# A change to a kernel

A Trainium2 kernel in raw Bass. Each change is traced through the code before it is run; then its result is given, and at the end why.

## The inputs

From the reference program:

~~~python
D_MODEL = 2048
BATCH = 1
SEQ = 256
DEPTH = 1
GRID_W = 64
CTX_LEN = 256
MIX_WIDTH = D_MODEL
ATT_WIDTH = MIX_WIDTH // 2
RWKV_WIDTH = MIX_WIDTH - ATT_WIDTH
ATT_HEAD_DIM = 128
N_Q_HEADS = ATT_WIDTH // ATT_HEAD_DIM
N_KV_HEADS = 2
GQA_GROUP = N_Q_HEADS // N_KV_HEADS
KV_WIDTH = N_KV_HEADS * ATT_HEAD_DIM
WINDOW = 128
BLOCK = 128
ROPE_BASE = 10000.0
RWKV_HEAD_DIM = 64
N_RWKV_HEADS = RWKV_WIDTH // RWKV_HEAD_DIM
LORA_W = 64
LORA_A = 64
LORA_G = 128
N_DIR = 2
ATT_IN = ATT_WIDTH + 2 * KV_WIDTH
RWKV_IN = 3 * RWKV_WIDTH + N_DIR * (LORA_W + LORA_A) + LORA_G
IN_WIDTH = ATT_IN + RWKV_IN
D_FF = 4 * D_MODEL
N_MOD = 6
NORM_EPS = 1e-6
GN_EPS = 64e-5
kernel_name = 'hybrid_swa_rwkv7_diffusion_block'
_drawn_inputs = setup_inputs
def setup_inputs(seed: int = 0) -> dict:
    key = jax.random.key(seed)
    ks = jax.random.split(key, 32)
    L, D, R = DEPTH, D_MODEL, RWKV_WIDTH
    f32 = jnp.float32
    def nrm(k, shape, scale):
        return jax.random.normal(k, shape, f32) * scale
    def gain(k, shape):
        return 1.0 + nrm(k, shape, 0.02)
    return {
        'x': nrm(ks[0], (BATCH, SEQ, D), 1.0),
        'c': nrm(ks[1], (BATCH, D), 1.0),
        'ctx': nrm(ks[2], (BATCH, CTX_LEN, D), 1.0),
        'c_ctx': nrm(ks[3], (D,), 1.0),
        'w_ada': nrm(ks[4], (L, D, N_MOD * D), D ** -0.5),
        'b_ada': nrm(ks[5], (L, N_MOD * D), 0.01),
        'g_pre_mix': gain(ks[6], (L, D)),
        'g_post_mix': gain(ks[7], (L, D)),
        'g_pre_mlp': gain(ks[8], (L, D)),
        'g_post_mlp': gain(ks[9], (L, D)),
        'w_in': nrm(ks[10], (L, D, IN_WIDTH), D ** -0.5),
        'attn_sink': nrm(ks[11], (L, N_Q_HEADS), 0.5),
        'rwkv_mu_prev': jax.random.uniform(ks[12], (L, RWKV_IN), f32, 0.0, 0.5),
        'rwkv_mu_next': jax.random.uniform(ks[13], (L, RWKV_IN), f32, 0.0, 0.5),
        'rwkv_w0': nrm(ks[14], (L, N_DIR, R), 0.5),
        'rwkv_w2': nrm(ks[15], (L, N_DIR, LORA_W, R), 0.5 * LORA_W ** -0.5),
        'rwkv_a0': nrm(ks[16], (L, N_DIR, R), 0.5),
        'rwkv_a2': nrm(ks[17], (L, N_DIR, LORA_A, R), 0.5 * LORA_A ** -0.5),
        'rwkv_g2': nrm(ks[18], (L, LORA_G, R), LORA_G ** -0.5),
        'rwkv_k_k': 0.85 + nrm(ks[19], (L, R), 0.05),
        'rwkv_k_a': 1.0 + nrm(ks[20], (L, R), 0.05),
        'rwkv_r_k': nrm(ks[21], (L, N_RWKV_HEADS, RWKV_HEAD_DIM), 0.1),
        'rwkv_ln_w': gain(ks[22], (L, R)),
        'rwkv_ln_b': nrm(ks[23], (L, R), 0.01),
        'w_out': nrm(ks[24], (L, D, D), D ** -0.5),
        'w_mlp_in': nrm(ks[25], (L, D, D_FF), D ** -0.5),
        'w_mlp_out': nrm(ks[26], (L, D_FF, D), D_FF ** -0.5),
    }
def setup_inputs(seed=0):
    import zlib
    import numpy as np
    out = dict(_drawn_inputs(seed))
    spreads = {}
    factors = {'b_ada': 3.135,
     'g_pre_mix': 3.761,
     'g_post_mix': 4.946,
     'g_pre_mlp': 19.216,
     'g_post_mlp': 60.556,
     'attn_sink': 8.0,
     'rwkv_ln_w': 113.61,
     'rwkv_ln_b': 200.0,
     'rwkv_k_k': 4.992}
    for name, (base, spread) in spreads.items():
        noise = np.random.default_rng([zlib.crc32(name.encode()), seed]).standard_normal(out[name].shape)
        drawn = base * np.exp(spread * noise) if base else spread * noise
        out[name] = jnp.asarray(drawn.astype(out[name].dtype))
    for name, factor in factors.items():
        out[name] = (out[name] * factor).astype(out[name].dtype)
    return out
~~~

## The kernel

This version passes the check below. Parts that the changes do not touch are left out, as marked.

~~~python
from contextlib import ExitStack
import numpy as np
import concourse.bass as bass
from concourse import mybir
F32 = mybir.dt.float32
F32R = mybir.dt.float32r
ALU = mybir.AluOpType
ACT = mybir.ActivationFunctionType
AX = mybir.AxisListType
P = 128
D = 2048
KT = D // P
SEQ, CTX = 256, 256
TOK = CTX + SEQ
NQ, NKV, HD = 8, 2, 128
GQ = NQ // NKV
# ... lines 17 to 21 left out
L = 64
NCH = TOK // L
HC = NCH // 2
# ... lines 25 to 75 left out
        self.eng, self.sem, self.base, self.n = eng, sem, 0, 0
# ... lines 77 to 87 left out
def build_program(nc, x, c, ctx_tok, c_ctx, w_ada, b_ada, g_pre_mix, g_post_mix, g_pre_mlp, g_post_mlp,
# ... lines 89 to 91 left out
    with stack:
        sem = lambda name: stack.enter_context(nc.semaphore(name))
        PS = [stack.enter_context(nc.psum_tensor(f"bank{b}", [P, 512], F32)) for b in range(8)]
# ... lines 95 to 192 left out
        zz = [ga.place(f"zz{d}", [P, NCH, P]) for d in range(2)]
        assert ga.at >= ta.at
        bda = [ga.place(f"bda{d}", [P, NCH, P]) for d in range(2)]
        bdk = [ga.place(f"bdk{d}", [P, NCH, P]) for d in range(2)]
        bdb = [ga.place(f"bdb{d}", [P, NCH, P]) for d in range(2)]
        aak = [ga.place(f"aak{d}", [P, NCH, P]) for d in range(2)]
# ... lines 199 to 202 left out
        vt = gh.place("vt", [P, NCH, P])
# ... lines 204 to 218 left out
        S_ = [gh.place(f"S{d}", [P, P]) for d in range(2)]
        U_ = [gh.place(f"U{d}", [P, P]) for d in range(2)]
        P_ = [gh.place(f"P{d}", [P, P]) for d in range(2)]
# ... lines 222 to 255 left out
        e_zero, e_bias, e_acc, e_red, e_gt = (sem("gate_zeroed"), sem("gate_bias_landed"), sem("gate_block_added"),
                                              sem("gate_partitions_summed"), sem("gate2_ready"))
        prm_T, prm_done = sem("params_transposed"), sem("params_in_columns")
        silu_sig, silu_done = sem("silu_sigmoid"), sem("silu_ready")
        row_out, row_T, mod_done = sem("mod_row_out"), sem("mod_transposed"), sem("mod_in_columns")
        ss_done, sq_done, xhat_done = sem("squares_summed"), sem("root_done"), sem("tokens_normed")
        xT_done, hm_done, hh_done, hl_done = sem("tokens_transposed"), sem("modulated"), sem("h_high"), sem("h_low")
        whi_ready, wlo_ready, w_used = sem("weights_high"), sem("weights_low"), sem("weights_used")
        ctx_out, rot_out = sem("context_kv_out"), sem("latent_qkv_out")
        kT_done, kT_out = sem("k_transposed"), sem("kT_out")
        slab_base, slab_done = sem("slab_base"), sem("slab_shifted")
        dve_s, act_s, pool_s = sem("vector_chain"), sem("scalar_chain"), sem("gpsimd_chain")
        a_qh, a_qT, a_qTo, a_sc, a_lg = sem("q_head_copied"), sem("q_transposed"), sem("qT_out"), sem("scores_done"), sem("negmax_ready")
        a_ex, a_pr, a_pT, a_pTo, a_o, a_oo = sem("exps_done"), sem("probs_ready"), sem("probs_transposed"), sem("pT_out"), sem("att_product"), sem("att_out")
        g_w, g_pc, g_kq, g_nr, g_rt, g_kk = sem("lora_landed"), sem("tile_params"), sem("k_squares"), sem("k_norms"), sem("k_roots"), sem("kk_ready")
        g_lo, g_sg, g_cum, g_ex, g_gg = sem("lora_products"), sem("sigmoids"), sem("decay_sums"), sem("decay_exps"), sem("gate_out")
        g_sa, g_bb, g_bd, g_ba = sem("rates_by_k"), sem("block_b_ready"), sem("operands_ready"), sem("block_a_ready")
        g_vb, g_am, g_ae, g_tr, g_to = sem("v_blocks"), sem("chunk_products"), sem("chunk_masked"), sem("tilde_transposed"), sem("tilde_out")
# ... lines 274 to 280 stand in the diff
        r_yb, r_bo, r_gg, r_mu, r_sq, r_bm, r_var, r_vt, r_sd, ft_done = (
            sem("y_out"), sem("bonus_ready"), sem("gate_kept"), sem("y_means"), sem("y_squares"), sem("means_read"),
            sem("y_variances"), sem("y_var_eps"), sem("y_roots"), sem("tile_done"))
        ft_init = sem("zero_blocks")
        t_lora = sem("lora_inputs")
        d_mh, d_ml = sem("mix_high"), sem("mix_low")
        hl_pool = sem("h_low_odd")
        d_out, d_ss, d_rt, d_xh = sem("out_evacuated"), sem("out_squares"), sem("out_roots"), sem("x1_normed")
        d_gp, d_dg, d_gm, d_gt, d_x, d_x1 = sem("gpost_landed"), sem("gate_diag"), sem("gate_rows"), sem("gate_ready"), sem("x_again"), sem("x1_ready")
        d_tr, d_hm, d_hh, d_hl = sem("x1_transposed"), sem("x1_modulated"), sem("h2_high"), sem("h2_low")
        e_re, e_ff = sem("mlp_relu"), sem("mlp_squared")
        f_fh, f_fl = sem("ff_high"), sem("ff_low")
        o_out, o_ss, o_rt, o_fin, o_st = (sem("mlp_evacuated"), sem("mlp_squares"), sem("mlp_root"), sem("result_ready"),
                                          sem("result_stored"))
        a_rc = sem("sums_inverted")
        pe_go, pool_go = sem("tensor_goes_on"), sem("gpsimd_goes_on")
        x_var, r_yc = sem("token_variances"), sem("y_centred")
        def chunk(d, n):
            return n if d == 0 else HC * (n // HC) + HC - 1 - n % HC
        DVE_LINKS = 21
        LBANK = (4, 6, 0, 1)
# ... lines 302 to 364 left out
        def _(pool):
# ... lines 366 to 391 left out
            for t in (*bda, *bdk, *bdb, vbd):
# ... lines 393 to 413 left out
            def turn(i, prep):
                if prep:
# ... lines 416 to 418 left out
                for d in range(2):
                    pool.wait_ge(g_bd, 2 * i + d + 1)
                    for h, hs in enumerate(halves):
                        copy(bda[d][hs, :, hs], ar[d][hs, :, 0:L], g_ba, 6 * i + 3 * d + h + 1)
                    copy(rch[d][:, :, :], ar[d][:, HC:NCH, L:P], g_ba, 6 * i + 3 * d + 3)
                if prep:
# ... lines 425 to 447 left out
        def _(act):
# ... lines 449 to 478 left out
            for b in range(8):
                A(modrow[:, b * 512:(b + 1) * 512], PS[b][0:2, :], ACT.Copy).then_inc(row_out, 1)
            for kt in range(KT):
# ... lines 482 to 484 left out
                A(hth[:, kt, :], hmod[:, kt % 4, :], ACT.Copy).then_inc(hh_done, 1)
            def high(m, i=0, n=SLOT):
# ... lines 487 to 493 left out
                A(whi[s][:, 0:n], raw[s][:, 0:n], ACT.Copy).then_inc(whi_ready, 1)
# ... lines 495 to 501 left out
            for t in range(2):
                A(ktk[:, t, :], PS[t][:, 0:256], ACT.Copy).then_inc(ctx_out, 1)
                A(vtk[:, t, :], PS[t][:, 256:512], ACT.Copy).then_inc(ctx_out, 1)
            def base(q, i, dst, mu, last=False):
                if not last:
# ... lines 507 to 511 left out
                A(dst, PS[q % 2][:, 0:n], ACT.Copy, scale=mu).then_inc(slab_base, 1)
# ... lines 513 to 524 left out
            for j in range(2):
                e = 2 * (turns - 1) + j
                base(q0 + j + 2 * (turns - 1), 0, s_kv[:, e, :], mu0[:, T_K + e:T_K + e + 1], last=j == 1)
            act.wait_ge(m_acc, M_GROUPS * KT)
            for g in range(NKV):
                act.wait_ge(kT_done, g + 1)
                A(ktr[:, g, :], PS[g][:, :], ACT.Copy).then_inc(kT_out, 1)
            act.wait_ge(s_sink, 16)
            def queries_out(h):
                act.wait_ge(a_qT, h + 2)
                A(qT[:, :, :].rearrange("p a n -> p (a n)"), PS[2][:, 0:256], ACT.Copy, scale=float(HD) ** -0.5).then_inc(a_qTo, 1)
# ... lines 536 to 541 left out
            def head(h, j, ahead=3):
                for t in range(2):
                    act.wait_ge(a_pT, 2 * h + t + 1)
                    A(pT[:, t, :], PS[5 + t][:, :], ACT.Copy).then_inc(a_pTo, 1)
# ... lines 546 to 550 left out
                A(mixt[:, bass.ds(h, 1), :].rearrange("p a n -> p (a n)"), PS[7][:, 0:SEQ], ACT.Copy).then_inc(a_oo, 1)
# ... lines 552 to 562 left out
            def prep_square(t):
                act.wait_ge(g_pc, t + 1)
                if not fresh(t):
                    act.wait_ge(g_cum, 2 * t)
                A(sgt[0][:, :], s_kv[:, bass.ds(t, 1), :].rearrange("p a n -> p (a n)"), ACT.Square, scale=pc[:, C_KK:C_KK + 1]).then_inc(g_kq, 1)
            def prep_root(t):
                act.wait_ge(g_nr, t + 1)
                if not fresh(t):
                    act.wait_ge(g_kb, 2 * t)
                A(kd[0][:, :], PS[2][:, :], ACT.Sqrt).then_inc(g_rt, 1)
            def prep_sigmoid(t, k):
                act.wait_ge(g_lo, 5 * t + k + 1)
                if k == 2 and not fresh(t):
                    act.wait_ge(g_bb, 4 * t)
                A((sgt, sat)[k // 2][k % 2][:, :], PS[(5, 7, 2, 5)[k]][:, :], ACT.Sigmoid, bias=pc[:, C_W0 + k:C_W0 + k + 1]).then_inc(g_sg, 1)
            def prep_exp(t, d):
                act.wait_ge(g_cum, 2 * t + d + 1)
                if not fresh(t):
                    act.wait_ge(g_el, 2 * t)
                o = 1 - d
                A(ep[d][:, :, o:o + L], cum[d][:, :].rearrange("p (c t) -> p c t", t=L), ACT.Exp, scale=-DECAY).then_inc(g_ex, 1)
                act.wait_ge(g_ex, 4 * t + 2 * d + 1)
                A(cum[d][:, :], cum[d][:, :], ACT.Exp, scale=DECAY).then_inc(g_ex, 1)
            def prep_gate(t):
                act.wait_ge(g_lo, 5 * t + 5)
# ... lines 588 to 595 stand in the diff
                    act.wait_ge(c_so, 2 * (NCH - 1) * i)
                act.wait_ge(g_ex, 4 * i + 4)
                for d in range(2):
                    A(elast[d][:, :], ep[d][:, :, L if d == 0 else 0], ACT.Copy).then_inc(g_el, 1)
                for q, (d, k, g) in enumerate(TURNED):
                    act.wait_ge(g_tr, 10 * i + q + 1)
                    A((bkt, bbt)[k][d][:, HC * g:HC * g + HC, :], PS[4 + q % 2 * 2][:, :], ACT.Copy).then_inc(g_to, 1)
                for g in range(2):
                    act.wait_ge(g_tr, 10 * i + 9 + g)
                    A(vt[:, HC * g:HC * g + HC, :], PS[4 + 2 * g][:, :], ACT.Copy).then_inc(g_to, 1)
                if prep:
                    prep_square(i + 1)
                for l in range(LEVELS):
                    for s, (d, g) in enumerate(STREAMS):
                        act.wait_ge(g_xt, 4 * LEVELS * i + 4 * l + s + 1)
                        A(bdk[d][:, HC * g:HC * g + HC, :], PS[LBANK[s]][:, :], ACT.Copy).then_inc(g_xo, 1)
                    if prep:
                        for step in PREP.get(l, ()):
                            step(i + 1)
                act.wait_ge(g_el, 2 * i + 2)
                for n in range(NCH):
                    for d in range(2):
# ... lines 618 to 624 stand in the diff
                            A(Se[d][:, :], S_[d][:, :], ACT.Copy, scale=elast[d][:, ck:ck + 1]).then_inc(c_se, 1)
                    if read and n == 1:
                        read_square(i - 1)
                    if read and n == 3:
                        read_root(i - 1)
                    if n == 5:
                        move(i)
            def move(i):
                if not fresh(i):
                    act.wait_ge(ft_done, i)
                act.wait_ge(r_bo, i + 1)
                act.wait_ge(r_gg, i + 1)
                A(yb[:, 1, :], bonus[:, :], ACT.Copy).then_inc(r_mv, 1)
                A(gg[:, :], ggh[:, :], ACT.Copy).then_inc(r_mv, 1)
            def read_square(r):
                act.wait_ge(r_yc, r + 1)
                A(yq[:, 0, :], yb[:, 0, :], ACT.Square).then_inc(r_sq, 1)
            def read_root(r):
                act.wait_ge(r_vt, r + 1)
                A(yq[:, 0, :], yq[:, 1, :], ACT.Sqrt).then_inc(r_sd, 1)
            prep_square(0)
            for n in range(NCH):
                for step in PREP.get(n, ()):
# ... lines 648 to 652 left out
            def mix_high(t):
                A(h2h[:, 4 * t:4 * t + 4, :], mixt[:, 4 * t:4 * t + 4, :], ACT.Copy).then_inc(d_mh, 1)
# ... lines 655 to 687 left out
            for kt in range(KT):
                act.wait_ge(d_hm, kt + 1)
                A(h2h[:, kt, :], hm2[:, kt % 4, :], ACT.Copy).then_inc(d_hh, 1)
# ... lines 691 to 698 left out
            def hidden(i, j):
                act.wait_ge(w_used, 2 * i + (M_MO + j - 1))
                A(fsh[j][:, :], ffh[:, bass.ds(2 * i + j, 1), :].rearrange("p a n -> p (a n)"), ACT.Copy).then_inc(f_fh, 1)
# ... lines 702 to 718 left out
        def _(dve):
            ch = Chain(dve, dve_s)
            TT, TS, STT = nc.vector.tensor_tensor, nc.vector.tensor_scalar, nc.vector.scalar_tensor_tensor
# ... lines 722 to 820 left out
            def shift(q, i, dst, tile, last=False, between=lambda: None):
                if not last:
# ... lines 823 to 855 left out
            for j in range(2):
                e = 2 * (turns - 1) + j
                shift(q0 + e, 0, s_kv[:, e, :], T_K + e, last=j == 1, between=lambda: mods(turns - 1, j))
# ... lines 859 to 900 left out
            def prep_params(t):
                if not fresh(t):
                    dve.wait_ge(g_sg, 4 * t)
                nc.vector.tensor_copy(pc[:, 0:9], prm[:, P_FT:P_FT + 9 * FT].rearrange("p (v f) -> p v f", f=FT)[:, :, bass.ds(t, 1)]
                                      .rearrange("p v a -> p (v a)")).then_inc(g_pc, 1)
                dve.wait_ge(g_pc, t + 1)
                ch.link(TS(pc[:, 9:10], pc[:, C_KA:C_KA + 1], -1.0, 1.0, ALU.mult, ALU.add))
            def prep_inverse_norms(t):
# ... lines 909 to 911 left out
            def prep_unit_keys(t):
                STT(out=kk[:, :], in0=keys_of(t), scalar=pc[:, C_KK:C_KK + 1], in1=kd[0][:, :], op0=ALU.mult, op1=ALU.mult).then_inc(g_kk, 1)
                dve.wait_ge(g_kk, t + 1)
            def prep_sums(t, d):
                dve.wait_ge(g_sg, 4 * t + d + 1)
                if not fresh(t):
                    dve.wait_ge(g_bb, 4 * t)
                step = 1 if d == 0 else -1
                nc.vector.tensor_tensor_scan(cum[d][:, ::step], rst[d][:, ::step], sgt[d][:, ::step], 0.0, ALU.mult, ALU.add
                                             ).then_inc(g_cum, 1)
            def prep_rates(t, d):
                dve.wait_ge(g_sg, 4 * t + d + 3)
                ch.link(TS(kd[d][:, :], sat[d][:, :], pc[:, C_KA:C_KA + 1], pc[:, 9:10], ALU.mult, ALU.add))
                TT(sat[d][:, :], sat[d][:, :], kk[:, :], ALU.mult).then_inc(g_sa, 1)
                ch.link(TT(kd[d][:, :], kd[d][:, :], keys_of(t), ALU.mult))
            def prep_key_blocks(t, d):
                dve.wait_ge(g_ex, 4 * t + 2 * d + 2)
                if not fresh(t):
                    dve.wait_ge(g_tm, 4 * LEVELS * t)
                for hs in halves:
                    last = TT(bdk[d][hs, :, hs], c3(kd[d][hs, :]), c3(cum[d][hs, :]), ALU.mult)
                last.then_inc(g_kb, 1)
                if d == 1:
                    ch.link(TT(kb[:, :], kd[0][:, CTX:TOK], kd[1][:, CTX:TOK], ALU.add))
            def prep_reads(t, d):
                dve.wait_ge(g_ex, 4 * t + 2 * d + 1)
                if not fresh(t):
                    dve.wait_ge(g_ba, 6 * t)
                TT(ar[d][:, HC:NCH, L:P], c3(flat(s_r, t)), ep[d][:, HC:NCH, 1 - d:1 - d + L], ALU.mult)
# ... lines 941 to 949 stand in the diff
            wide = lambda b: PS[b][:, :].rearrange("p (c n) -> p c n", n=P)
            def bd(dst, src, d, cs):
                m = strict[d].rearrange("p (h t) -> p h t", h=2).unsqueeze(1).to_broadcast([P, HC, 2, L])
                return TT(dst[d][:, cs, :].rearrange("p c (h t) -> p c h t", h=2),
                          src.unsqueeze(2).to_broadcast([P, HC, 2, L]), m, ALU.mult)
            context = lambda d, k: PS[PAIR[d][0]][:, k * SEQ:(k + 1) * SEQ].rearrange("p (c n) -> p c n", n=L)
            def masked_start(t, d):
                if not fresh(t):
                    dve.wait_ge(g_tm, 4 * LEVELS * t)
                    dve.wait_ge(g_ze, 4 * LEVELS * t)
                for cs, src, k in ((low_, context(d, 0), 1), (high_, wide(PAIR[d][1])[:, :, 0:L], 2)):
                    dve.wait_ge(g_am, 6 * t + 3 * d + k)
                    ch.link(bd(dd, src, d, cs))
                    ch.link(TT(zn[d][:, cs, :], dd[d][:, cs, :], per(lv1[d]), ALU.mult))
# ... lines 964 to 970 stand in the diff
            def read_y(r):
                dve.wait_ge(c_yd, 8 * r + 8)
                nc.vector.tensor_copy(yb[:, 0, :], PS[6][:, 0:SEQ]).then_inc(r_yb, 1)
                ch.link(nc.vector.tensor_copy(pcr[:, :], prm[:, P_FT:P_FT + 9 * FT].rearrange("p (v f) -> p v f", f=FT)
                                              [:, C_LNW:C_LNB + 1, bass.ds(r, 1)].rearrange("p v a -> p (v a)")))
            def read_centre(r):
                dve.wait_ge(r_mu, r + 1)
                STT(out=yb[:, 0, :], in0=PS[5][:, 0:SEQ], scalar=-1.0 / L, in1=yb[:, 0, :], op0=ALU.mult, op1=ALU.add).then_inc(r_yc, 1)
                STT(out=yb[:, 1, :], in0=PS[5][:, SEQ:TOK], scalar=0.5, in1=flat(s_kv, r + FT)[:, CTX:TOK], op0=ALU.mult, op1=ALU.mult
                    ).then_inc(r_bm, 1)
            def read_variance(r):
                dve.wait_ge(r_var, r + 1)
                TS(yq[:, 1, :], PS[2][:, 0:SEQ], 1.0 / L, GN_EPS, ALU.mult, ALU.add).then_inc(r_vt, 1)
            def read_mix(r):
                dve.wait_ge(r_sd, r + 1)
                ch.link(nc.vector.reciprocal(yq[:, 1, :], yq[:, 0, :]))
                ch.link(TT(yb[:, 0, :], yb[:, 0, :], yq[:, 1, :], ALU.mult))
                ch.link(TS(yb[:, 0, :], yb[:, 0, :], pcr[:, 0:1], pcr[:, 1:2], ALU.mult, ALU.add))
                ch.link(TT(yb[:, 0, :], yb[:, 0, :], yb[:, 1, :], ALU.add))
                TT(flat(mixt, r + NQ), yb[:, 0, :], gg[:, :], ALU.mult).then_inc(ft_done, 1)
                dve.wait_ge(ft_done, r + 1)
            def keep_bonus(i):
                dve.wait_ge(g_gg, i + 1)
                if not fresh(i):
                    dve.wait_ge(r_mv, 2 * i)
                STT(out=bonus[:, :], in0=flat(s_r, i), scalar=pc[:, C_RK:C_RK + 1], in1=kb[:, :], op0=ALU.mult, op1=ALU.mult).then_inc(r_bo, 1)
                nc.vector.tensor_copy(ggh[:, :], ggn[:, :]).then_inc(r_gg, 1)
                dve.wait_ge(r_gg, i + 1)
                dve.wait_ge(r_bo, i + 1)
            def turn(i, read, prep):
# ... lines 1001 to 1028 stand in the diff
                            dve.wait_ge(c_s, 2 * (NCH - 1) * i + 2 * n + d + 1)
                            e = elast[d][:, ck:ck + 1]
                            if n == 0:
                                dve.wait_ge(g_el, 2 * i + d + 1)
                                TS(S_[d][:, :], PS[3 * d][:, 0:P], e, None, ALU.mult).then_inc(c_so, 1)
                            else:
# ... lines 1035 to 1042 stand in the diff
                        read_variance(i - 1)
                    if read and n == 4:
                        read_mix(i - 1)
                    if prep and n == NCH - 1:
                        masked_start(i + 1, 0)
            prep_params(0)
# ... lines 1049 to 1054 stand in the diff
            turn(0, False, True)
            with dve.Fori(1, FT - 1) as i:
                ch.enter(i, DVE_LINKS, 1)
                turn(i, True, True)
            ch.leave(FT - 2)
            turn(FT - 1, True, False)
            read_y(FT - 1)
            ch.link(nc.vector.memset(ones[:, :], 1.0))
            for b in range(4):
                TT(diag[:, 4 * b:4 * b + 4, :], ident.unsqueeze(1).to_broadcast([P, 4, P]),
                   modc[:, M_GT1 + 4 * b:M_GT1 + 4 * b + 4, 0:1].to_broadcast([P, 4, P]), ALU.mult).then_inc(d_dg, 1)
                if b == 1:
                    read_centre(FT - 1)
            read_variance(FT - 1)
            def mix_low(t):
                dve.wait_ge(d_mh, t + 1)
                TT(h2l[:, 4 * t:4 * t + 4, :], mixt[:, 4 * t:4 * t + 4, :], h2h[:, 4 * t:4 * t + 4, :].bitcast(F32),
                   ALU.subtract).then_inc(d_ml, 1)
            dve.wait_ge(r_bm, FT)
# ... lines 1074 to 1095 left out
            for t in range(2):
                for b in range(4):
                    part = slice(b * 512, b * 512 + 512)
                    last = STT(out=mm_[:, t, part], in0=PS[4 * t + b][:, :], scalar=stat[:, 18 + t:19 + t], in1=gates[:, 0, part],
                               op0=ALU.mult, op1=ALU.mult)
                ch.link(last)
# ... lines 1102 to 1156 left out
            for t in range(2):
                for b in range(4):
                    part = slice(b * 512, b * 512 + 512)
                    last = STT(out=ffo[:, t, part], in0=PS[4 * t + b][:, :], scalar=stat[:, 18 + t:19 + t], in1=gates[:, 1, part],
                               op0=ALU.mult, op1=ALU.mult)
                ch.link(last)
                TT(fin[:, t, :], ffo[:, t, :], x1[:, t, :], ALU.add).then_inc(o_fin, 1)
        @block.tensor
        def _(pe):
            mm, tr = nc.tensor.matmul, nc.tensor.transpose
# ... lines 1167 to 1175 left out
            def ada_rows(i, slots, first=False, final=False):
                for k in slots:
                    pe.wait_ge(ada_landed[k], 16 * i + 16)
                    for b in range(3):
                        last = mm(PS[4 * (k % 2) + b][0:2, :], silc[:, 2 * i + k // 2, :], ada[k][:, b * 512:(b + 1) * 512], start=first and k < 2, stop=final and k >= 2)
                    last.then_inc(ada_used, 1)
# ... lines 1182 to 1185 left out
            for h in range(2):
                for j in range(2):
                    last = mm(PS[4 * h + 3][0:2, :], pick[:, j, :], aacc[:, h, j, :], start=j == 0, stop=j == 1)
                last.then_inc(ada_sum, 1)
# ... lines 1190 to 1205 left out
            for kt in range(KT):
# ... lines 1207 to 1210 left out
                for bank, t, w in groups:
                    ts = slice(t * P, (t + 1) * P)
                    for n, (a_, b_) in enumerate(parts(hth[:, kt, ts], htl[:, kt, ts], s, w)):
                        last = mm(bank[:, :], a_, b_, start=kt == 0 and n == 0, stop=kt == KT - 1 and n == 2)
                last.then_inc(w_used, 1)
            def slab_tile(q, i, tok):
# ... lines 1217 to 1224 left out
                for kt in range(KT):
                    w = slice(kt * P, (kt + 1) * P)
                    for k, (a_, b_) in enumerate(parts(hth[:, kt, tok], htl[:, kt, tok], s, w)):
                        last = mm(PS[q % 2][:, 0:n], b_, a_, start=kt == 0 and k == 0, stop=kt == KT - 1 and k == 2)
                last.then_inc(w_used, 1)
# ... lines 1230 to 1236 left out
            def mod_sum(acc, k0):
                for k in range(4):
                    last = mm(PS[2][:, k0 + k:k0 + k + 1], acc[:, k * P:(k + 1) * P], onec[:, :], start=True, stop=True)
                return last
            pe.wait_ge(rot_out, 1)
            pe.wait_ge(m_acc, KT * (M_EARLY + 1))
            for g in range(M_EARLY):
                last = mod_sum(macc[g], 4 * g)
            last.then_inc(m_red, 1)
# ... lines 1246 to 1270 left out
            def scores(h):
# ... lines 1272 to 1274 left out
                for t in range(2):
                    mm(PS[(3, 0)[h % 2] + t][:, :], qT[:, t, :], ktr[:, h // GQ, :], start=True, stop=True).then_inc(a_sc, 1)
# ... lines 1277 to 1280 left out
            for h in range(NQ):
# ... lines 1282 to 1291 left out
                for t in range(2):
                    pe.wait_ge(a_pTo, 2 * h + t + 1)
                    for k in range(4):
                        last = mm(PS[7][:, t * P:(t + 1) * P], vtk[:, k, h // GQ * HD:(h // GQ + 1) * HD], pT[:, t, k * P:(k + 1) * P],
                                  start=k == 0, stop=k == 3)
                last.then_inc(a_o, 1)
            pe.wait_ge(t_lora, 2)
            pe.wait_ge(a_oo, NQ + 1)
            def prep_norms(t):
                pe.wait_ge(g_kq, t + 1)
                mm(PS[2][:, :], ones_bd, sgt[0][:, :], start=True, stop=True).then_inc(g_nr, 1)
            def prep_lora(t, k):
                if k == 0:
                    pe.wait_ge(g_w, 48 * t + 48)
                if k == 2:
                    pe.wait_ge(g_rt, t + 1)
                if k > 2:
                    pe.wait_ge(g_sg, 4 * t + k - 2)
                if k < 4:
                    src, hs = (s_w, s_a)[k // 2], halves[k % 2]
                    ins = mm(PS[(5, 7, 2, 5)[k]][:, :], wsl[hs, k // 2, :], src[hs, :], start=True, stop=True)
                else:
                    ins = mm(PS[7][:, 0:SEQ], wsl[:, 2, :], s_g[:, :], start=True, stop=True)
                ins.then_inc(g_lo, 1)
            PAIR = [(2, 5, 7), (0, 1, 3)]
            def pair_products(t, d):
                pe.wait_ge(g_bb, 4 * t + 2 * d + 2)
                pe.wait_ge(g_kb, 2 * t + d + 1)
                pe.wait_ge(g_bd, 2 * t + d + 1)
                if d == 0:
                    pe.wait_ge(g_sg, 4 * t + 4)
                    pe.wait_ge(g_gg, t + 1)
                for k, lhs in enumerate((bdb[d], bdk[d])):
                    for c_ in range(HC):
                        last = mm(PS[PAIR[d][0]][:, k * SEQ + c_ * L:k * SEQ + (c_ + 1) * L], lhs[:, c_, :], ar[d][:, c_, 0:L],
                                  start=True, stop=True)
                last.then_inc(g_am, 1)
                for k, lhs in enumerate((bdb[d], bdk[d])):
                    for c_ in range(HC):
# ... lines 1331 to 1338 stand in the diff
                mm(PS[5][:, :], ones_bd, yb[:, :, :].rearrange("p a n -> p (a n)"), start=True, stop=True).then_inc(r_mu, 1)
            def read_variances(r):
                pe.wait_ge(r_sq, r + 1)
                pe.wait_ge(r_bm, r + 1)
                mm(PS[2][:, 0:SEQ], ones_bd, yq[:, 0, :], start=True, stop=True).then_inc(r_var, 1)
            def y_known(n, d):
                c_ = chunk(d, n) - HC
                y = PS[6][:, c_ * L:(c_ + 1) * L]
                mm(y, S_[d][:, :], rch[d][:, c_, :], start=n == HC and d == 0, stop=False)
                mm(y, vt[:, HC + c_, :], ark[d][:, c_, :], start=False, stop=False)
            def y_last(n, d):
                c_ = chunk(d, n) - HC
                mm(PS[6][:, c_ * L:(c_ + 1) * L], U_[d][:, :], arb[d][:, c_, :], start=False,
                   stop=n == NCH - 1 and d == 1).then_inc(c_yd, 1)
            def turn(i, read, prep):
                pair_products(i, 1)
                if read:
                    pe.wait_ge(r_yb, i)
                for q, (d, k, g) in enumerate(TURNED):
                    if q >= 2:
                        pe.wait_ge(g_to, 10 * i + q - 1)
                    for c_ in range(HC):
                        t_ = tr(PS[4 + q % 2 * 2][:, c_ * P:(c_ + 1) * P], (bdk, bdb)[k][d][:, HC * g + c_, :], ident)
                    t_.then_inc(g_tr, 1)
                pe.wait_ge(g_vb, 2 * i + 2)
                for g in range(2):
                    pe.wait_ge(g_to, 10 * i + 7 + g)
                    for c_ in range(HC):
                        t_ = tr(PS[4 + 2 * g][:, c_ * P:(c_ + 1) * P], vbd[:, HC * g + c_, :], ident)
                    t_.then_inc(g_tr, 1)
                def turn_x(z, s, d, g):
                    for k in range(HC):
                        t_ = tr(PS[LBANK[s]][:, k * P:(k + 1) * P], z[d][:, HC * g + k, :], ident)
                    t_.then_inc(g_xt, 1)
                for s, (d, g) in enumerate(STREAMS):
# ... lines 1374 to 1380 stand in the diff
                    n = 4 * LEVELS * i + 4 * l
                    for s, (d, g) in enumerate(STREAMS):
                        pe.wait_ge(g_xo, n + s + 1)
                        for k in range(HC):
# ... lines 1385 to 1390 stand in the diff
                    for s, (d, g) in enumerate(STREAMS):
                        pe.wait_ge(g_te, n + s + 1)
                        for k in range(HC):
                            ck = HC * g + k
                            last = mm(PS[LBANK[s]][:, k * P:(k + 1) * P], bdb[d][:, ck, :], (zz if l else zn)[d][:, ck, :], start=True, stop=True)
                        last.then_inc(g_zm, 1)
                    if l < LEVELS - 1:
                        for s, (d, g) in enumerate(STREAMS):
                            pe.wait_ge(g_ze, n + s + 1)
# ... lines 1400 to 1412 stand in the diff
                        read_variances(i - 1)
                    if prep and n == 5:
                        if read:
                            pe.wait_ge(r_vt, i)
                        pair_products(i + 1, 0)
# ... lines 1418 to 1424 stand in the diff
                            mm(PS[3 * d][:, 0:P], bkt[d][:, ck, :], vt[:, ck, :], start=True, stop=False)
                    if n >= HC:
                        for d in range(2):
                            y_known(n, d)
                    for d in range(2):
# ... lines 1430 to 1435 stand in the diff
            for l in range(LEVELS):
                for step in PREP.get(l, ()):
                    step(0)
            pair_products(0, 0)
            turn(0, False, True)
            with pe.Fori(1, FT - 1) as i:
                turn(i, True, True)
            turn(FT - 1, True, False)
            read_means(FT - 1)
            for b in range(4):
                pe.wait_ge(d_dg, b + 1)
                mm(PS[(0, 1, 3, 4)[b]][:, :], ones[:, :], diag[:, 4 * b:4 * b + 4, :].rearrange("p k n -> p (k n)"),
                   start=True, stop=True).then_inc(d_gm, 1)
                if b == 2:
                    read_variances(FT - 1)
            pe.wait_ge(d_gt, 4)
            pe.wait_ge(r_vt, FT)
            for kt in range(KT):
# ... lines 1454 to 1458 left out
                for b in range(8):
                    ts = slice(b // 4 * P, (b // 4 + 1) * P)
                    w = slice(b % 4 * 512, b % 4 * 512 + 512)
                    for n, (a_, b_) in enumerate(parts(h2h[:, kt, ts], h2l[:, kt, ts], s, w)):
                        last = mm(PS[b][:, :], a_, b_, start=kt == 0 and n == 0, stop=kt == KT - 1 and n == 2)
                last.then_inc(w_used, 1)
            pe.wait_ge(d_x1, 2)
            pe.wait_ge(d_xh, 2)
            for kt in range(KT):
                if kt >= 4:
                    pe.wait_ge(d_hm, kt - 3)
                for t in range(2):
                    t_ = mm(PS[kt % 4][:, t * P:(t + 1) * P], x1[:, t, kt * P:(kt + 1) * P], dg2[:, t, :], start=True, stop=True)
                t_.then_inc(d_tr, 1)
            pe.wait_ge(d_hl, KT)
            for cb in range(4):
                with pe.Fori(0, KT // 2) as i:
                    for j in range(2):
# ... lines 1477 to 1480 left out
                        for kt in range(KT):
                            for k, (a_, b_) in enumerate(parts(h2h[:, kt, :], h2l[:, kt, :], s, slice(kt * P, (kt + 1) * P))):
                                last = mm(PS[j][:, 0:SEQ], b_, a_, start=kt == 0 and k == 0, stop=kt == KT - 1 and k == 2)
                        last.then_inc(w_used, 1)
                pe.wait_ge(e_acc, KT * (cb + 1) + 4)
                mm(PS[2 + cb][:, :], ones[:, :], gates[:, 1, cb * 512:(cb + 1) * 512], start=True, stop=True).then_inc(e_red, 1)
            pe.wait_ge(e_re, F_FF + 2)
            pe.wait_ge(e_gt, 4)
            def mlp_out(i, j, first=False, final=False):
# ... lines 1490 to 1493 left out
                for b in range(8):
                    ts = slice(b // 4 * P, (b // 4 + 1) * P)
                    w = slice(b % 4 * 512, b % 4 * 512 + 512)
                    for n, (a_, b_) in enumerate(parts(fsh[j][:, ts], fsl[j][:, ts], s, w)):
                        last = mm(PS[b][:, :], a_, b_, start=first and n == 0, stop=final and n == 2)
                last.then_inc(w_used, 1)
# ... lines 1500 to 1525 left out
~~~

## The check

Each version is built for the chip and then run in the instruction-level simulator with its race detector on. The run must end, and the outputs must be finite and agree with the reference within bounds. A version can fail by a data race, a semaphore race, a deadlock, NaN or inf, wrong values, a read of memory that it has not written, or a refusal by the build. The simulator fills memory that was never written with NaN and refuses most reads of bytes that still belong to an earlier tile.

## Change 1, to the kernel above

~~~diff
--- before.py
+++ after.py
@@ -274,7 +274,7 @@
         g_z1, g_xt, g_xo, g_tm, g_te, g_zm, g_ze = (sem("z_started"), sem("x_transposed"), sem("x_out"), sem("t_product"),
                                                     sem("t_masked"), sem("z_product"), sem("z_added"))
         c_se = sem("state_decayed")
-        g_kb, r_mv = sem("key_blocks_ready"), sem("bonus_and_gate_moved")
+        g_kb, r_mv, g_aa = sem("key_blocks_ready"), sem("bonus_and_gate_moved"), sem("rates_bank_masked")
         g_el, c_p, c_po, c_u, c_uo, c_s, c_so = (sem("last_decays"), sem("p_product"), sem("p_out"), sem("u_product"),
                                                  sem("u_out"), sem("state_product"), sem("state_out"))
         c_yd = sem("y_added")
@@ -588,8 +588,8 @@
                 if not fresh(t):
                     act.wait_ge(r_gg, t)
                 A(ggn[:, :], PS[7][:, 0:SEQ], ACT.Copy).then_inc(g_gg, 1)
-            PREP = {0: [prep_root, lambda t: prep_sigmoid(t, 0)], 1: [lambda t: prep_sigmoid(t, 1), lambda t: prep_sigmoid(t, 2)],
-                    2: [lambda t: prep_sigmoid(t, 3), lambda t: prep_exp(t, 0)], 3: [lambda t: prep_exp(t, 1), prep_gate]}
+            PREP = {1: [prep_root, lambda t: prep_sigmoid(t, 0)], 2: [lambda t: prep_sigmoid(t, 1), lambda t: prep_sigmoid(t, 2)],
+                    3: [lambda t: prep_sigmoid(t, 3), lambda t: prep_exp(t, 0)], 4: [lambda t: prep_exp(t, 1), prep_gate]}
             def turn(i, read, prep):
                 if not fresh(i):
                     act.wait_ge(c_yd, 8 * i)
@@ -618,7 +618,7 @@
                         act.wait_ge(c_p, 2 * NCH * i + 2 * n + d + 1)
                         if n:
                             act.wait_ge(c_so, 2 * (NCH - 1) * i + 2 * n + d - 1)
-                        A(P_[d][:, :], PS[3 * d][:, 0:P], ACT.Copy).then_inc(c_po, 1)
+                        A(P_[d][:, :], PS[3 * d + 1][:, 0:P], ACT.Copy).then_inc(c_po, 1)
                     if 0 < n < NCH - 1:
                         for d in range(2):
                             ck = chunk(d, n)
@@ -941,9 +941,9 @@
                 STT(out=ar[d][:, :, 0:L], in0=c3(kk[:, :]), scalar=-1.0, in1=ep[d][:, :, d:d + L],
                     op0=ALU.mult, op1=ALU.mult).then_inc(g_bd, 1)
                 dve.wait_ge(g_bd, 2 * t + d + 1)
-            PREP = {0: [prep_inverse_norms], 1: [prep_unit_keys, lambda t: prep_sums(t, 0)],
-                    2: [lambda t: prep_sums(t, 1), lambda t: prep_rates(t, 0)],
-                    3: [lambda t: prep_rates(t, 1), lambda t: prep_reads(t, 0)], 4: [lambda t: prep_reads(t, 1)]}
+            PREP = {1: [prep_inverse_norms], 2: [prep_unit_keys, lambda t: prep_sums(t, 0)],
+                    3: [lambda t: prep_sums(t, 1), lambda t: prep_rates(t, 0)],
+                    4: [lambda t: prep_rates(t, 1), lambda t: prep_reads(t, 0)]}
             PAIR = [(2, 5, 7), (0, 1, 3)]
             low_, high_ = slice(0, HC), slice(HC, NCH)
             per = lambda m: m.unsqueeze(1).to_broadcast([P, HC, m.free_size()])
@@ -964,7 +964,10 @@
                     TT(zn[d][:, cs, :], zn[d][:, cs, :], per(ident), ALU.add).then_inc(g_z1, 1)
             def masked_rest(t, d):
                 TT(arb[d][:, :, :], wide(PAIR[d][1])[:, :, L:P], per(incl[d]), ALU.mult)
-                bd(aak, context(d, 1), d, low_)
+                last = bd(aak, context(d, 1), d, low_)
+                if d == 1:
+                    last.then_inc(g_aa, 1)
+            def masked_keys(t, d):
                 dve.wait_ge(g_am, 6 * t + 3 * d + 3)
                 bd(aak, wide(PAIR[d][2])[:, :, 0:L], d, high_)
                 TT(ark[d][:, :, :], wide(PAIR[d][2])[:, :, L:P], per(incl[d]), ALU.mult).then_inc(g_ae, 1)
@@ -1001,28 +1004,32 @@
                 if read:
                     read_y(i - 1)
                 masked_start(i, 1)
-                for d in range(2):
-                    masked_rest(i, d)
-                keep_bonus(i)
-                if prep:
-                    prep_params(i + 1)
+                masked_rest(i, 1)
                 for l in range(LEVELS):
                     for s, (d, g) in enumerate(STREAMS):
                         dve.wait_ge(g_tm, 4 * LEVELS * i + 4 * l + s + 1)
                         TT(bdb[d][:, HC * g:HC * g + HC, :], PS[LBANK[s]][:, :].rearrange("p (c n) -> p c n", n=P),
                            per(lvt[d][l]), ALU.mult).then_inc(g_te, 1)
+                    if l == 0:
+                        keep_bonus(i)
+                        if prep:
+                            prep_params(i + 1)
+                        masked_rest(i, 0)
                     for s, (d, g) in enumerate(STREAMS):
                         cs = slice(HC * g, HC * g + HC)
                         dve.wait_ge(g_zm, 4 * LEVELS * i + 4 * l + s + 1)
                         TT(zz[d][:, cs, :], (zz if l else zn)[d][:, cs, :], PS[LBANK[s]][:, :].rearrange("p (c n) -> p c n", n=P), ALU.add
                            ).then_inc(g_ze, 1)
+                    if l == 0:
+                        masked_keys(i, 0)
+                        masked_keys(i, 1)
                     if prep:
                         for step in PREP.get(l, ()):
                             step(i + 1)
                 for n in range(NCH):
                     for d in range(2):
                         dve.wait_ge(c_u, 2 * NCH * i + 2 * n + d + 1)
-                        nc.vector.tensor_copy(U_[d][:, :], PS[3 * d + 1][:, 0:P]).then_inc(c_uo, 1)
+                        nc.vector.tensor_copy(U_[d][:, :], PS[3 * d + 1][:, P:2 * P]).then_inc(c_uo, 1)
                     if n < NCH - 1:
                         for d in range(2):
                             ck = chunk(d, n)
@@ -1035,8 +1042,11 @@
                                 dve.wait_ge(c_se, 2 * (NCH - 2) * i + 2 * n + d - 1)
                                 STT(out=S_[d][:, :], in0=PS[3 * d][:, 0:P], scalar=e, in1=Se[d][:, :], op0=ALU.mult, op1=ALU.add
                                     ).then_inc(c_so, 1)
-                    if prep and n in (0, 3):
-                        prep_key_blocks(i + 1, n // 3)
+                    if prep and n == 0:
+                        prep_key_blocks(i + 1, 0)
+                    if prep and n == 3:
+                        prep_reads(i + 1, 1)
+                        prep_key_blocks(i + 1, 1)
                     if read and n == 1:
                         read_centre(i - 1)
                     if read and n == 2:
@@ -1049,6 +1059,7 @@
             for l in range(LEVELS):
                 for step in PREP.get(l, ()):
                     step(0)
+            prep_reads(0, 1)
             for d in range(2):
                 prep_key_blocks(0, d)
             masked_start(0, 0)
@@ -1331,8 +1342,8 @@
                         last = mm(PS[PAIR[d][1 + k]][:, c_ * P:(c_ + 1) * P], lhs[:, HC + c_, :], ar[d][:, HC + c_, :],
                                   start=True, stop=True)
                     last.then_inc(g_am, 1)
-            PREP = {0: [prep_norms, lambda t: prep_lora(t, 0)], 1: [lambda t: prep_lora(t, 1), lambda t: prep_lora(t, 2)],
-                    2: [lambda t: prep_lora(t, 3), lambda t: prep_lora(t, 4)]}
+            PREP = {1: [prep_norms, lambda t: prep_lora(t, 0)], 2: [lambda t: prep_lora(t, 1), lambda t: prep_lora(t, 2)],
+                    3: [lambda t: prep_lora(t, 3), lambda t: prep_lora(t, 4)]}
             def read_means(r):
                 pe.wait_ge(r_yb, r + 1)
                 pe.wait_ge(r_mv, 2 * r + 2)
@@ -1374,7 +1385,7 @@
                     if s < 2:
                         pe.wait_ge(g_to, 10 * i + 9 + s)
                     if s == 2:
-                        pe.wait_ge(g_ae, 2 * i + 2)
+                        pe.wait_ge(g_aa, i + 1)
                     pe.wait_ge(g_z1, 4 * i + s + 1)
                     turn_x(zn, s, d, g)
                 for l in range(LEVELS):
@@ -1385,6 +1396,8 @@
                             ck = HC * g + k
                             last = mm(PS[LBANK[s]][:, k * P:(k + 1) * P], dd[d][:, ck, :], bdk[d][:, ck, :], start=True, stop=True)
                         last.then_inc(g_tm, 1)
+                    if l == 1:
+                        pe.wait_ge(g_ae, 2 * i + 2)
                     if prep:
                         for step in PREP.get(l, ()):
                             step(i + 1)
@@ -1400,13 +1413,17 @@
                             turn_x(zz, s, d, g)
                 pe.wait_ge(g_ze, 4 * LEVELS * i + 4 * LEVELS)
                 pe.wait_ge(g_ba, 6 * i + 6)
+                def known_p(n, d):
+                    ck = chunk(d, n)
+                    return mm(PS[3 * d + 1][:, 0:P], aak[d][:, ck, :], vt[:, ck, :], start=True, stop=n == 0)
                 for n in range(NCH):
                     for d in range(2):
                         ck = chunk(d, n)
                         if n:
                             pe.wait_ge(c_so, 2 * (NCH - 1) * i + 2 * n + d - 1)
-                            mm(PS[3 * d][:, 0:P], bda[d][:, ck, :], S_[d][:, :], start=True, stop=False)
-                        mm(PS[3 * d][:, 0:P], aak[d][:, ck, :], vt[:, ck, :], start=n == 0, stop=True).then_inc(c_p, 1)
+                            mm(PS[3 * d + 1][:, 0:P], bda[d][:, ck, :], S_[d][:, :], start=False, stop=True).then_inc(c_p, 1)
+                        else:
+                            known_p(n, d).then_inc(c_p, 1)
                     if read and n == 0:
                         read_means(i - 1)
                     if read and n == 2:
@@ -1418,7 +1435,7 @@
                     for d in range(2):
                         ck = chunk(d, n)
                         pe.wait_ge(c_po, 2 * NCH * i + 2 * n + d + 1)
-                        mm(PS[3 * d + 1][:, 0:P], zz[d][:, ck, :], P_[d][:, :], start=True, stop=True).then_inc(c_u, 1)
+                        mm(PS[3 * d + 1][:, P:2 * P], zz[d][:, ck, :], P_[d][:, :], start=True, stop=True).then_inc(c_u, 1)
                     if n < NCH - 1:
                         for d in range(2):
                             ck = chunk(d, n)
@@ -1430,6 +1447,7 @@
                         pe.wait_ge(c_uo, 2 * NCH * i + 2 * n + d + 1)
                         if n < NCH - 1:
                             mm(PS[3 * d][:, 0:P], bbt[d][:, chunk(d, n), :], U_[d][:, :], start=False, stop=True).then_inc(c_s, 1)
+                            known_p(n + 1, d)
                     if n >= HC:
                         for d in range(2):
                             y_last(n, d)
~~~

### Trace

1. Hunks in order.
- Semaphores: adds `g_aa`.
- ACT `PREP`: keys 0..3 become 1..4.
- ACT P copy: reads `PS[3 * d + 1]` (banks 1, 4) instead of `PS[3 * d]` (banks 0, 3).
- DVE `PREP`: keys 0..3 become 1..4, and `prep_reads(t, 1)` leaves the table.
- `masked_rest`: split. The part on `PAIR[d][2]` (bank 7 or 3) becomes `masked_keys`; for d=1 the aak write of the low chunks increments `g_aa`.
- DVE `turn`: only `masked_rest(i, 1)` stays ahead of the levels. `keep_bonus`, `prep_params(i + 1)` and `masked_rest(i, 0)` go after the four `g_te` of level 0; `masked_keys` goes after the `g_ze` of level 0. U is read from columns P:2P.
- DVE chunk loop: `prep_reads(i + 1, 1)` runs at n=3.
- DVE prologue: `prep_reads(0, 1)` after the level steps.
- PE `PREP`: keys 0..2 become 1..3.
- PE `turn`: stream 2 waits `g_aa` i+1; `g_ae` 2i+2 is waited at l=1.
- PE chunk loop: `known_p`, P in columns 0:P and U in P:2P of banks 1 and 4, and `known_p(n + 1, d)` issued after the state product.

2. Does P's new accumulation survive in a bank it shares with U? For d=0, bank 1: `known_p(0, 0)` has `start=True, stop=True`, then ACT copies P (`c_po`). PE waits `c_po` and writes U with `start=True` into columns P:2P. DVE copies U (`c_uo`). PE waits `c_uo`, then `known_p(1, 0)` with `start=True`. The Trainium skill's PSUM page says a first matmul clears the written bits of the whole bank, data untouched; at that moment U has already been read. The next write to bank 1 is `bda` with `start=False` at n=1, which finds its bits set and adds. At n=5 `pair_products(i + 1, 0)` uses banks 2, 5, 7; the means use 5 and the variances 2; y uses 6. Nothing falls between the halves of P. At n=7 no `known_p` follows. The sum holds.

3. Does any engine read bank 1 or 4 while PE writes it in that loop? ACT's read of P ends before the U product by `pe.wait_ge(c_po, ...)`; DVE's read of U ends before `known_p(n + 1, d)` by `pe.wait_ge(c_uo, 2 * NCH * i + 2 * n + d + 1)`. Before n=0 the level traffic in LBANK 4 and 1 is closed by `pe.wait_ge(g_ze, 4 * LEVELS * i + 4 * LEVELS)`. No collision appears.

4. Is bank 0 or 1 overwritten by `turn_x` before `masked_rest(i, 1)` has read it? It reads bank 1 (arb) and then bank 0 (aak), incrementing `g_aa` on the last. The skill describes VectorE as a strict FIFO whose next operation waits for the pipe to empty, so the second completion covers the first. PE waits `g_aa` i+1 before stream 2 (bank 0) and hence stream 3 (bank 1). The delayed reads of banks 2, 5, 7 and 3 are covered by `g_ae` 2i+2 at l=1, before `prep_norms` writes bank 2, before `prep_lora` writes 5 and 7, and before the state product writes bank 3.

5. `LEVELS` is on a line left out. DVE's old table had key 4, holding the only call that writes `ar[1]` and increments `g_bd` for d=1; the passing code therefore ran level 4, so the new keys up to 4 are reached.

6. `prep_params` moved; who waits for `g_pc`? ACT does, in `prep_square(t)`: `act.wait_ge(g_pc, t + 1)`, unconditional. In ACT's `turn` the call is
`if prep: prep_square(i + 1)`
and it stands before `for l in range(LEVELS):`, whose body has `act.wait_ge(g_xt, ...)` and the bdk copy `.then_inc(g_xo, 1)`. No hunk touches that call; the ACT hunks cover only the table and the P copy.

Turn 0, called as `turn(0, False, True)`, so prep is true:
- In the prologue `prep_params(0)` brought `g_pc` to 1.
- ACT, after the `g_to` copies, waits `g_pc >= 2` in `prep_square(1)`. So far `g_xo` is 0.
- PE issues the four `turn_x(zn, ...)`, giving `g_xt` 4, then at l=0 waits `pe.wait_ge(g_xo, n + s + 1)` = 1, ahead of the product that increments `g_tm`.
- DVE finishes `masked_start(0, 1)` and `masked_rest(0, 1)`, enters l=0 and waits `g_tm >= 1`.
- DVE's `prep_params(1)`, which would bring `g_pc` to 2, stands after the four `g_te` operations of l=0, hence after `g_tm` 4.

So ACT waits for DVE's `g_pc`, DVE for PE's `g_tm`, PE for ACT's `g_xo`.

7. Can anything break that circle? `g_pc` is incremented only by the `tensor_copy` in `prep_params` in the printed lines; `g_xo` only by ACT's level loop; `g_tm` only by PE's level product. The printed GPSIMD `turn` increments `g_ba`, not these. A queue runs its waits in order, so ACT cannot reach the bdk copy past the blocked wait; the skill gives ScalarE a strict FIFO. Before the change `prep_params(i + 1)` preceded the level loop on DVE, so `g_pc` 2 came without any `g_tm`. That order has gone.

8. Could ACT already have passed that wait? `prep_square(0)` needs 1, `prep_square(1)` needs 2; the second statement of `prep_params`, `ch.link(TS(...))`, increments the chain semaphore and not `g_pc`. The value stays 1.

9. Remaining places, briefly. `prep_reads(0, 1)` in the prologue waits `g_ex` 3, supplied by ACT's `prep_exp(0, 1)`, now under key 4 of a loop over `NCH` = 8 trips, and it precedes `pair_products(0, 1)`'s `g_bd` 2. In later turns `prep_reads(i + 1, 1)` at n=3 comes before `prep_key_blocks(i + 1, 1)`. Neither adds an earlier fault.

10. Weighing. Bank sharing, the split masks and the postponed preparation are ordered by the lines quoted. The circle over `g_pc`, `g_tm` and `g_xo` is met in turn 0 on every schedule and precedes any output of the mixing part. The forecast is a stop with ACT, DVE and PE waiting on each other.

Verdict before the run: it deadlocks (chance of passing: 3 in 100).

### Result

The version deadlocked.

~~~text
DeadlockException: Deadlock detected!
simulate(): machine quiescent with 46 timeline(s) still parked — deadlock:
  core 0 I-1540: parked on SemWait { wait: SyncWait { sync_type: semaphore, id: 165, ant_name: Some("tile_params"), wait_mode: sem_ge_imm, wait_value: Some(2), wait_reg: None }, receive_overhead_ns: 4 }
  core 0 I-331: parked on SemWait { wait: SyncWait { sync_type: semaphore, id: 202, ant_name: Some("y_added"), wait_mode: sem_ge_imm, wait_value: Some(64), wait_reg: None }, receive_overhead_ns: 0 }
  core 0 I-3366: parked on SemWait { wait: SyncWait { sync_type: semaphore, id: 187, ant_name: Some("t_product"), wait_mode: sem_ge_imm, wait_value: Some(1), wait_reg: None }, receive_overhead_ns: 7 }
  core 0 I-6354: parked on SemWait { wait: SyncWait { sync_type: semaphore, id: 186, ant_name: Some("x_out"), wait_mode: sem_ge_imm, wait_value: Some(1), wait_reg: None }, receive_overhead_ns: 29 }
[cut]
~~~

## Trying a fix

Step 6 of the trace found this circle: tile_params at 2 is ScalarE's g_pc wait in prep_square(1), t_product at 1 is VectorE's g_tm, and x_out at 1 is TensorE's g_xo. ScalarE's square must follow its level 0 copies.

~~~diff
--- before.py
+++ after.py
@@ -589,5 +589,5 @@
                     act.wait_ge(r_gg, t)
                 A(ggn[:, :], PS[7][:, 0:SEQ], ACT.Copy).then_inc(g_gg, 1)
-            PREP = {1: [prep_root, lambda t: prep_sigmoid(t, 0)], 2: [lambda t: prep_sigmoid(t, 1), lambda t: prep_sigmoid(t, 2)],
+            PREP = {0: [prep_square], 1: [prep_root, lambda t: prep_sigmoid(t, 0)], 2: [lambda t: prep_sigmoid(t, 1), lambda t: prep_sigmoid(t, 2)],
                     3: [lambda t: prep_sigmoid(t, 3), lambda t: prep_exp(t, 0)], 4: [lambda t: prep_exp(t, 1), prep_gate]}
             def turn(i, read, prep):
@@ -604,6 +604,4 @@
                     act.wait_ge(g_tr, 10 * i + 9 + g)
                     A(vt[:, HC * g:HC * g + HC, :], PS[4 + 2 * g][:, :], ACT.Copy).then_inc(g_to, 1)
-                if prep:
-                    prep_square(i + 1)
                 for l in range(LEVELS):
                     for s, (d, g) in enumerate(STREAMS):
@@ -643,5 +641,4 @@
                 act.wait_ge(r_vt, r + 1)
                 A(yq[:, 0, :], yq[:, 1, :], ACT.Sqrt).then_inc(r_sd, 1)
-            prep_square(0)
             for n in range(NCH):
                 for step in PREP.get(n, ()):
~~~

The four g_xo increments of level 0 now precede the g_pc wait, so g_tm, g_te and prep_params can follow. TensorE asks for g_kq only at level 1, and the prologue still squares tile 0 first through key 0. The bank and count orders of the chunk loop look closed. The risk is a second fault that the early stop hid, most likely in GPSIMD waits on left-out lines that assume the old order. Chance of passing: 83 in 100.

The patched version passed the check.

The run confirms that the order is closed; the patched version was not run on a chip. The patch cures the fault and keeps every hunk's intent, giving up the square's place ahead of the level 0 copies. "must follow" is too strong: `keep_bonus(i)` and `prep_params(i + 1)` could go back ahead of DVE's level loop, at the cost of their postponement. Dropping `prep_square(0)` leans on the left-out body of the prologue's `PREP` loop.

## Why change 1 failed

The circle follows from the order of the waits in the code, since a queue stops at a wait that is not met. In the passing kernel `prep_params(i + 1)` stood before DVE's level loop and needed no `g_tm` of its own turn, so ACT's square could stand ahead of its copies.

A chip would hang too (not run), since the same semaphore waits cannot be satisfied; the debugging page names unsatisfiable semaphore waits as a cause of hangs.

The trace in hindsight. The forecast of the trace was right, and step 6 decided it.

Step 4 is false in "whose next operation waits for the pipe to empty": the VectorE page adds that a next operation that is not held starts earlier, so that sentence alone does not close the order of the two reads.

Step 8 says `ch.link` "increments the chain semaphore"; the body of `Chain` is left out. The message supports its conclusion that `g_pc` stays short of 2. Step 5 infers `LEVELS` from the old key 4.

The recounts in step 9 hold: `g_ex` 3, `g_bd` 2, `NCH` 8. The patched version keeps the bank sharing and split masks of steps 2 to 4, which the simulator accepted there.

To carry over. When a semaphore's increment is moved later on one engine, past that engine's waits, find every other engine's wait on it and check that no work standing behind that wait feeds, directly or through a third engine, the waits now in front of the increment.
